# A change to a kernel

A Trainium2 kernel in Tile. Each change is traced through the code before it is run; then its result is given, and at the end why.

## The inputs

From the reference program:

~~~python
D_MODEL = 1024
BATCH = 1
SEQ = 1024
DEPTH = 1
DEC_BATCH = 8
DEC_SEQ = 16
PAST_LEN = 512
CHUNK = 64
MIX_WIDTH = D_MODEL
DN_WIDTH = MIX_WIDTH // 2
DN_HEADS = 4
DN_HEAD_DIM = DN_WIDTH // DN_HEADS
CONV_WIDTH = 4
CONV_CH = 3 * DN_WIDTH
POOL_WIDTH = MIX_WIDTH - DN_WIDTH
POOL_WINDOWS = (2, 4, 8, 16)
POOL_GROUPS = len(POOL_WINDOWS)
POOL_GROUP_DIM = POOL_WIDTH // POOL_GROUPS
POOL_HIST = max(POOL_WINDOWS) - 1
D_FF = 2816
N_IN = 4 * DN_WIDTH + 2 * DN_HEADS + POOL_WIDTH
EPS = 1e-6
kernel_name = "hybrid_deltanet_pool_macaron_step"
_drawn_inputs = setup_inputs
def setup_inputs(seed: int = 0) -> dict:
    key = jax.random.key(seed)
    ks = jax.random.split(key, 24)
    f32 = jnp.float32
    nrm = lambda k, shape, s: jax.random.normal(k, shape, f32) * s
    dt = jnp.exp(jax.random.uniform(ks[10], (DEPTH, DN_HEADS), f32, np.log(1e-3), np.log(1e-1)))
    return {
        "x_prompt": nrm(ks[0], (BATCH, SEQ, D_MODEL), 1.0),
        "x_sample": nrm(ks[1], (DEC_BATCH, DEC_SEQ, D_MODEL), 1.0),
        "state_delta": nrm(ks[2], (DEPTH, DEC_BATCH, DN_HEADS, DN_HEAD_DIM, DN_HEAD_DIM), 0.05),
        "state_conv": nrm(ks[3], (DEPTH, DEC_BATCH, CONV_WIDTH - 1, CONV_CH), 1.0),
        "state_pool": nrm(ks[4], (DEPTH, DEC_BATCH, POOL_HIST, POOL_WIDTH), 1.0),
        "norm_ffn1": 1.0 + nrm(ks[5], (DEPTH, D_MODEL), 0.02),
        "w_ffn1_gate": nrm(ks[6], (DEPTH, D_MODEL, D_FF), D_MODEL ** -0.5),
        "w_ffn1_up": nrm(ks[7], (DEPTH, D_MODEL, D_FF), D_MODEL ** -0.5),
        "w_ffn1_down": nrm(ks[8], (DEPTH, D_FF, D_MODEL), D_FF ** -0.5),
        "norm_mix": 1.0 + nrm(ks[9], (DEPTH, D_MODEL), 0.02),
        "w_in": nrm(ks[11], (DEPTH, D_MODEL, N_IN), D_MODEL ** -0.5),
        "conv_w": nrm(ks[12], (DEPTH, CONV_WIDTH, CONV_CH), CONV_WIDTH ** -0.5),
        "a_log": jnp.log(jax.random.uniform(ks[13], (DEPTH, DN_HEADS), f32, 1.0, 16.0)),
        "dt_bias": dt + jnp.log(-jnp.expm1(-dt)),
        "o_norm": 1.0 + nrm(ks[14], (DEPTH, DN_HEAD_DIM), 0.02),
        "w_pool": nrm(ks[15], (DEPTH, POOL_GROUPS, POOL_GROUP_DIM, POOL_GROUP_DIM), POOL_GROUP_DIM ** -0.5),
        "pool_scale": 1.0 + nrm(ks[16], (DEPTH, POOL_WIDTH), 0.02),
        "w_out": nrm(ks[17], (DEPTH, MIX_WIDTH, D_MODEL), MIX_WIDTH ** -0.5),
        "norm_ffn2": 1.0 + nrm(ks[18], (DEPTH, D_MODEL), 0.02),
        "w_ffn2_gate": nrm(ks[19], (DEPTH, D_MODEL, D_FF), D_MODEL ** -0.5),
        "w_ffn2_up": nrm(ks[20], (DEPTH, D_MODEL, D_FF), D_MODEL ** -0.5),
        "w_ffn2_down": nrm(ks[21], (DEPTH, D_FF, D_MODEL), D_FF ** -0.5),
        "norm_final": 1.0 + nrm(ks[22], (D_MODEL,), 0.02),
    }
def setup_inputs(seed=0):
    import zlib
    import numpy as np
    out = dict(_drawn_inputs(seed))
    spreads = {}
    factors = {'norm_ffn1': 4.562,
     'o_norm': 8.0,
     'pool_scale': 5.667,
     'norm_ffn2': 8.0,
     'norm_final': 2.812}
    for name, (base, spread) in spreads.items():
        noise = np.random.default_rng([zlib.crc32(name.encode()), seed]).standard_normal(out[name].shape)
        drawn = base * np.exp(spread * noise) if base else spread * noise
        out[name] = __import__('jax').numpy.asarray(drawn.astype(out[name].dtype))
    for name, factor in factors.items():
        out[name] = (out[name] * factor).astype(out[name].dtype)
    return out
~~~

## The kernel

This version passes the check below. Parts that the changes do not touch are left out, as marked.

~~~python
from contextlib import ExitStack
import concourse.bass as bass
import concourse.tile as tile
from concourse import mybir
from concourse._compat import with_exitstack
F32 = mybir.dt.float32
F32R = mybir.dt.float32r
AF = mybir.ActivationFunctionType
ALU = mybir.AluOpType
AX = mybir.AxisListType
P = 128
PRIO = 0
D = 1024
KT = D // P
DFF = 2816
NF = DFF // P
SEQ = 1024
NB, NS = 8, 16
TOK = SEQ + NB * NS
# ... lines 20 to 25 stand in the diff
C_E16 = 12 * P
C_IND = C_E16 + 16
C_REC = C_IND + 8
C_END = C_REC + 64
@with_exitstack
def trunk(ctx: ExitStack, tc: tile.TileContext, xin, s0, convst, poolst, cm_in, vec_in, small_in,
          wg1, wu1, wd1, win, wab_in, wpool_in, wout, wg2, wu2, wd2,
          y_out, pdelta, pconv, ppool, sdelta, sconv, spool, x_keep, *g_keep):
    nc = tc.nc
    V, A, G, T, SY = nc.vector, nc.scalar, nc.gpsimd, nc.tensor, nc.sync
    class Products:
        t = 0.0
        def put(self, r, time):
            self.t += time
        def matmul(self, out, lhs, rhs, **k):
            n = 1
            for d in out.shape[1:]:
                n *= d
            self.put(nc.tensor.matmul(out, lhs, rhs, **k),
                     n / 2400 + .003 if lhs.dtype == F32R else max(n, lhs.shape[-1]) / 600)
        def transpose(self, out, lhs, rhs):
            self.put(nc.tensor.transpose(out, lhs, rhs), out.shape[-1] / 1200)
    T = Products()
# ... lines 49 to 55 left out
    def pt(tag, shape=None):
        t = psum.tile([P, 512], F32, tag=tag, name=nm("ps_" + tag))
        return t
# ... lines 59 to 70 left out
    def region(tag, dt=F32):
        return main.tile([P, SIZE[tag]], dt, tag=tag, name=nm(tag))
# ... lines 73 to 75 left out
    def x_new(c):
        X[c] = [region(f"x{c}{i}").rearrange("p (k n) -> p k n", k=KT // 2) for i in range(2)]
# ... lines 78 to 82 left out
    def xk(c, k):
        return X[c][k // 4][:, k % 4, :]
    class Slots:
        def __init__(self):
            self.mem, self.n = {}, {}
        def place(self, t, *items):
            o = 0
            for tag, cols, bufs in items:
                for _ in range(bufs):
                    self.mem.setdefault(tag, []).append(t[:, o:o + cols])
                    o += cols
            assert o <= t.shape[-1], (o, items)
        def get(self, tag, *dims, slot=None):
            ring = self.mem[tag]
            if slot is None:
                slot = self.n.get(tag, 0)
                self.n[tag] = slot + 1
            size = 1
            for d in dims:
                size *= d
            t = ring[slot % len(ring)][:, :size]
            if len(dims) == 2:
                t = t.rearrange("p (a b) -> p a b", a=dims[0])
            if len(dims) == 3:
                t = t.rearrange("p (a b c) -> p a b c", a=dims[0], b=dims[1])
            return t
    W = {}
    pending = []
    def pace(ins, most=1):
        with tc.issue_after(ins):
            for _ in range(min(most, len(pending))):
                pending.pop(0)()
    def weights(raws, splits):
        W.update(raws=raws, splits=splits, i=0)
    def load_unit(src, rows=None, e=None):
        return split_unit(fetch_unit(src, rows), e)
    def fetch_unit(src, rows=None, most=1):
        i = W["i"]
        W["i"] += 1
        m = len(rows) * P if rows else src.shape[-1]
        raw = region(W["raws"][i % len(W["raws"])])[:, :m]
        if rows:
            o = 0
            while o < len(rows):
                n = 1
                while o + n < len(rows) and rows[o + n] == rows[o] + n:
                    n += 1
                ins = SY.dma_start(raw[:, o * P:(o + n) * P], src[:, rows[o] * P:(rows[o] + n) * P]).ins
                o += n
        else:
            ins = SY.dma_start(raw, src).ins
        pace(ins, most)
        return i, raw
    def split_unit(unit, e=None):
        i, raw = unit
        m = raw.shape[-1]
        hi, lo = [region(t, F32R)[:, :m] for t in W["splits"][i % len(W["splits"])]]
        A.copy(hi, raw)
        (e or V).tensor_sub(lo, raw, hi.bitcast(F32))
        return [t.rearrange("p (k c) -> p k c", c=P) for t in (hi, lo)]
# ... lines 143 to 145 left out
    def mm3(out, whi, wlo, mhi, mlo, start, stop):
        T.matmul(out, whi, mhi, start=start, stop=False)
        T.matmul(out, whi, mlo, start=False, stop=False)
        T.matmul(out, wlo, mhi, start=False, stop=stop)
# ... lines 150 to 168 left out
    def rstd_rest(n, accs, r):
        if not isinstance(accs, list):
            accs = [accs]
        at = [min(i, n - P) for i in range(0, n, P)]
        ss = pt("d")[:, :len(at)]
        for i, a in enumerate(at):
            for j, acc in enumerate(accs):
                T.matmul(ss[:, i:i + 1], acc[:, a:a + P], ones[:, 0:1], start=j == 0, stop=j == len(accs) - 1)
        rt = const.tile([P, 4], F32, tag="rt", name=nm("rt"), bufs=3)[:, :len(at)]
        V.tensor_scalar(rt, ss, 1.0 / D, EPS, ALU.mult, ALU.add)
        G.tensor_tensor(rt, rt, mhalf[:, :len(at)], ALU.pow)
        yield
        pr = pt("d")[:, :n]
        for i, a in enumerate(at):
            T.matmul(pr[:, a:a + P], rt[:, i:i + 1].to_broadcast([P, P]), ident, start=True, stop=True)
        A.copy(r, pr)
        return pr
    def rstd_of(c, tmp, r, fast):
        for _ in rstd_parts(c, tmp, r, fast):
            pass
        return r
    def scale_split(c, wi, hi, lo, tiles=range(KT)):
        for k in tiles:
            w = vec[:, wi * 8 + k:wi * 8 + k + 1]
            A.mul(hi[k], xk(c, k), w)
            V.scalar_tensor_tensor(lo[k], xk(c, k), w, hi[k].bitcast(F32), ALU.mult, ALU.subtract)
    def h_tiles(c):
        n = CHUNKS[c][1]
# ... lines 197 to 204 stand in the diff
        def split(name, src):
            t = region(f"B{STEPS.index(name)}", F32R)[:, :8 * N].rearrange("p (s k n) -> p s k n", s=2, k=4)
            A.copy(t[:, 0], src)
            V.tensor_sub(t[:, 1], src, t[:, 0].bitcast(F32))
            op[name] = [[t[:, s, k, :] for k in range(4)] for s in range(2)]
        (l1, l2), (r1, r2) = X[1], X[2]
        for c in (1, 2):
            r = ns.get("r", N)
            for _ in rstd_parts(c, lambda tag: ns.get(tag, 512), r):
                yield
            for k in range(KT):
# ... lines 216 to 270 stand in the diff
            V.tensor_mul(sg, pg, RB)
            A.activation(sg, sg, AF.Silu)
# ... lines 273 to 285 stand in the diff
            A.mul(c3, be, -1.0)
            return c3, sm
        def left_gate(al, g1, g2):
            p1, ga = gs.get("p1", N), pt("b")[:, :N]
            w1 = piece(g1)
            product(al, w1, op["B11"])
            A.copy(p1, al)
            w2 = piece(g2)
            product(ga, w2, op["B21"])
            V.tensor_add(p1, p1, ga)
            A.activation(p1, p1, AF.Silu)
            return p1, w1, w2
        def right_gate(al, sm, g2, c3):
            c2, de = gs.get("c2", N), pt("d")[:, :N]
            product(al, piece(sm), op["T2"], False)
            V.tensor_sub(c2, al, c3)
            product(de, piece(sm, g2), op["B22"])
            V.tensor_add(c2, c2, de)
            A.activation(c2, c2, AF.Silu)
            return c2
        def right_up(f, al, g1, u1, c2, c3):
# ... lines 307 to 317 stand in the diff
        op = {}
        build = operands(wi, op)
        def opening():
            raws = [gs.get("raw", 1024) for _ in range(4)]
            w = [[r[:, i * 512:(i + 1) * 512] for r in raws[2 * f:2 * f + 2] for i in range(2)] for f in range(2)]
            for i, (src, j) in enumerate(((wg, 0), (wu, 0), (wg, 1), (wu, 1))):
                x0[i]()
                SY.dma_start(w[0][j + 2 * (src is wu)], src[0][:, j * 512:(j + 1) * 512])
            SY.dma_start(ident, cm_in[:, :P])
            for src, raw in zip((wg, wu), raws[2:]):
                ins = SY.dma_start(raw, src[1]).ins
            pace(ins, len(pending))
            ps = [(pt("b")[:, :N0], pt("a")[:, :N0]) for _ in range(2)]
            g1, g2, u1, u2 = w[0]
            ws = []
            for i, src in enumerate((g1, u1, g2, u2)):
                scale_split(0, wi, *H, range(2 * i, 2 * i + 1))
                if i % 2 == 0:
                    ws.append(piece(src))
                scale_split(0, wi, *H, range(2 * i + 1, 2 * i + 2))
                if i % 2 == 1:
                    ws.append(piece(src))
                    product(ps[0][0], ws[i - 1], H0[i // 2], i == 1, i == 3)
                    product(ps[0][1], ws[i], H0[i // 2], i == 1, i == 3)
            done = [gated0(f, *ps[f]) for f in range(2)]
# ... lines 343 to 357 left out
        for _ in norm:
            pass
        for f in range(2 if x0 else 0, ahead):
            g1, g2, u1, u2 = load(f)
            pg, pu = pt("b")[:, :N0], pt("a")[:, :N0]
            done = gated0(f, pg, pu)
            product(pg, piece(g1), H0[0], True, False)
            product(pg, piece(g2), H0[1], False, True)
            next(done)
            product(pu, piece(u1), H0[0], True, False)
            next(build, None)
            product(pu, piece(u2), H0[1], False, True)
            next(done)
            next(build, None)
        for _ in build:
            pass
        temps()
        for f in range(ahead, NF):
            g1, g2, u1, u2 = w = load(f)
            c3, sm = fifth(w)
            al = pt("a")[:, :N]
            p1, w1, w2 = left_gate(al, g1, g2)
            pg, pu = pt("b")[:, :N0], pt("c")[:, :N0]
            done = gated0(f, pg, pu)
# ... lines 382 to 393 stand in the diff
        nxt = None
        for f in range(ahead):
            if not nxt:
                w = load(f, 2)
                nxt = w, fifth(w)
            (g1, g2, u1, u2), (c3, sm) = nxt
            al = pt("a")[:, :N]
# ... lines 401 to 445 stand in the diff
        x_new(0)
        x0 = []
        for i in range(2):
            for j in range(2):
                o = i * 4 * N0 + j * 2 * N0
                x0.append(lambda i=i, j=j, o=o: SY.dma_start(
                    X[0][i][:, 2 * j:2 * j + 2, :].rearrange("p k n -> p (k n)"), src[:, o:o + 2 * N0]))
        H = h_tiles(0)
        cs = Slots()
        cs.place(region("A4"), ("sg", N0, 2), ("su", N0, 1), ("rb", N0, 1))
        cs.place(region("A5", F32R), ("go", 2 * N0, 2))
        ns = Slots()
        ns.place(region("A6"), ("nacc", 512, 1), ("nsq", 512, 2))
        RB = cs.get("rb", N0)
        norm = rstd_parts(0, lambda tag: ns.get(tag, 512), RB, True, 4)
        if first:
            for c in (1, 2):
                x_new(c)
                pending.append(lambda c=c: x_dma(c, xin))
        else:
            for t in x0:
                t()
            for c in (1, 2):
                x_dma(c, x_keep, True)
            scale_split(0, wi, *H)
# ... lines 471 to 505 stand in the diff
        n = 2 * CHUNKS[c][1]
        left = list(rows)
        for tag in where:
            t = region(tag, F32R)
# ... lines 510 to 516 stand in the diff
        for i in range(2):
            pending.append(lambda i=i: SY.dma_start(X[c][i].rearrange("p k n -> p (k n)"), dram[:, o + i * n:o + (i + 1) * n]))
    def rest():
        while pending:
# ... lines 521 to 527 stand in the diff
    cm = region("Q")[:, :C_END]
    SY.dma_start(cm, cm_in)
    def cmat(c):
        return cm[:, c:c + P]
    ms.place(region("A4"), ("raw", WIDE, 2), ("ss", 32, 2), ("sss", 32, 2), ("ucar", 60, 1), ("cst", 288, 1))
    ms.place(region("A5"), ("Xs", 768, 1), ("DT", 512, 1), ("MV", 512, 1), ("DTs", P, 1), ("Vns", P, 1))
    ms.place(region("A6"), ("z", WIDE, 1), ("Vc", 64, 1), ("Uc", 64, 1), ("tu", 64, 1), ("wpl", P, 1), ("sso", 1, 8), ("tt", 1, 8),
             ("half", 8, 1), ("small", 8, 1), ("nega", NH, 1), ("cout", 36, 1), ("Xss", 192, 1), ("Vc", 64, 1), ("vn", P, 2),
             ("sc", 120, 2), ("av", 80, 1), ("gm", 32, 1))
    ms.place(region("R2"), ("eglS", 32, 1), ("scout", 288, 1), ("Vcs", 16, 2), ("Ucs", 16, 1), ("tus", 16, 1))
    ms.place(region("R3"), ("big", 1024, 1))
    ms.place(region("B0"), ("k", 640, 1), ("q", 640, 1), ("gate", 640, 2))
    ms.place(region("B6"), ("k", 640, 1), ("q", 640, 1), ("kd", 512, 2), ("r", P, 1), ("rs", P, 1))
    ms.place(region("B1"), ("Vn", 512, 2), ("Tt", 512, 1), ("merge", 512, 1), ("U", 512, 1))
    ms.place(region("B2"), ("U", 512, 1), ("v", 640, 1), ("rstd", 640, 1), ("S", P, 5), ("vns", P, 1))
    ms.place(region("B3", F32R), ("ozh", 640, 1), ("ozl", 640, 1), ("omh", 640, 1), ("oml", 640, 1))
    ms.place(region("B5"), ("vs", 512, 2), ("AT", 512, 2), ("osb", P, 4))
    rb = mt("rstd", 640)
    small = mt("small", 8)
    SY.dma_start(small, small_in)
# ... lines 548 to 569 left out
    R = [mt("big", 512), rb[:, :320], rb[:, 320:]]
    ROWS = ((0, 1, 2, 0), (1, 0, 2, 1))
    def mix_block(blk, hb, extra, zrow):
        chunks = [0] if blk == 0 else [1, 2]
        nu = 4 if blk == 0 else 5
        nt = nu * P
# ... lines 576 to 636 left out
        def project(w, evac):
            whi, wlo = w
            for i, ((o, n), (hi, lo)) in enumerate(zip(offs, H)):
                ps = pt("a")[:, :n]
# ... lines 641 to 654 left out
        def conv_proj(j, h):
            ti = j * 4 + h
            w = load_mix(win[ti], 'qkv'[j])
            raw = mt("raw", WIDE)
# ... lines 659 to 691 left out
        def oz_split(src, hi=None, lo=None, e=None):
            if hi is None:
                hi, lo = mt("ozh", 640), mt("ozl", 640)
# ... lines 695 to 699 left out
        def get(tag, n, *dims):
            return mt(tag, 4, *dims)[:, :n] if n > 1 else mt(tag + "s", 1, *dims)
# ... lines 702 to 765 left out
        def inverse(pw):
            n, Vn, Vc = pw["n"], pw["Vn"], pw["Vc"]
            Xs = get("Xs", n, 192)
# ... lines 769 to 860 left out
        def chain(h, pw, gate):
            n = pw["n"]
            done = []
# ... lines 864 to 902 left out
        def chain_sample(h, pw, gate):
# ... lines 904 to 936 left out
            for j in range(2):
                ps = pt("c")
# ... lines 939 to 956 left out
        def means(g):
            win_ = WINS[g]
            w = load_mix(win[16 + g], 'm')
            raw = mt("raw", WIDE)
# ... lines 961 to 973 left out
            parts = [(raw[:, 0:527].unsqueeze(1), 0, z[:, :512].unsqueeze(1), 512)]
            if blk == 1:
                parts.append((sv, 527, z[:, 512:640].rearrange("p (b t) -> p b t", b=NB), NS))
            for src, base, dst, L in parts:
# ... lines 978 to 984 left out
                sm = cur[:, :, have - L:have]
# ... lines 986 to 992 left out
        def mapped(g, z, wpl):
            for o, n in offs:
                ps = pt("d")[:, :n]
# ... lines 996 to 998 left out
        def part_of(w, h):
# ... lines 1000 to 1032 left out
            if w == "x":
                om[h] = oz_split(mz[h][0][:, :nt], mt("omh", 640), mt("oml", 640), G)
                yield 1.5
            if w == "o":
                oz = oz_split(gt[h][:, :nt])
                yield 1.5
                yield from out_part(h, oz, om[h])
                return 0.5
            if w == "r":
                sq = mt("z", 640)
                for c in (1, 2):
                    rstd_of(c, pair(z2, sq[:, :320], sq[:, 320:]), R[c], True)
                yield 1
        return part_of
    def pair(acc, *sq):
        turn = [0]
        def get(tag):
            if tag == "nacc":
                return acc
            turn[0] += 1
            return sq[turn[0] % 2]
# ... lines 1054 to 1060 stand in the diff
    blocks = {"A": mix_block(0, hb, ahead, lambda g: z2 if g % 2 == 0 else mt("z", WIDE))}
    def second():
        rows = []
        for tag in ("A0", "A1", "A2", "A3", "B4"):
            t = region(tag, F32R)
            rows += [t[:, i * 320:(i + 1) * 320] for i in range(SIZE[tag] // 320)]
        hb = {c: [rows[16 * (c - 1) + 8 * s:16 * (c - 1) + 8 * s + 8] for s in range(2)] for c in (1, 2)}
        for c in (1, 2):
            scale_split(c, 1, *hb[c])
        blocks["B"] = mix_block(1, hb, kept, lambda g: mt("z", WIDE))
        yield 1.5
    kept = {}
    def spill():
        x_dma(0, x_keep, True)
        kept.update(ms_extra(region("x00"), 640))
        xs = region("x01")
        ms.place(xs, ("S8", 1024, 1), ("kds", P, 2), ("vss", P, 2), ("ATs", P, 2), ("Us", P, 2))
# ... lines 1078 to 1087 left out
    after = {n: set() for n in names}
# ... lines 1089 to 1131 left out
    T.t = 0.0
    done, live = {}, {}
    cur = None
    left = list(urgent)
    while left or fill or live or cur:
# ... lines 1137 to 1139 left out
        if cur is None and fill and all(i in done for i in after[fill[0]]):
# ... lines 1141 to 1148 left out
        else:
            raise AssertionError((left[:9], fill[:3]))
        T.t = max(T.t, e[0])
        if e[1] is None:
            e[1] = task(n)
        try:
            lat = next(e[1])
        except StopIteration as stop:
            lat = None
            done[n] = e[0] if stop.value is None else T.t + stop.value * 1.35
        if lat is None:
            if cur and cur[0] == n:
                cur = None
            else:
                del live[n]
        else:
            e[0] = T.t + lat * 1.35
            if cur and cur[0] == n:
                cur[1:] = e
    SY.dma_start(pconv, cout.rearrange("p t j -> p (t j)"))
# ... lines 1169 to 1194 stand in the diff
            x, w = xk(c, k), vec[:, 24 + k:25 + k]
            if k in pool:
                A.mul(x, x, w)
                G.tensor_tensor(x, x, r, ALU.mult)
# ... lines 1199 to 1207 stand in the diff
    r, c = i[:, None], i[None, :]
    same = r // 16 == c // 16
    mats = [r == c, r <= c, r > c, (r <= c) & same, (r > c) & same, same]
    for s in (16, 32, 64):
        mats.append((r // (2 * s) == c // (2 * s)) & (r // s % 2 == 0) & (c // s % 2 == 1))
    out = [m.astype(np.float32) * np.ones((P, P), np.float32) for m in mats]
    out += [-out[5], np.where(out[1] > 0, 0, -1e30).astype(np.float32), np.where(out[3] > 0, 0, -1e30).astype(np.float32)]
    out.append((r % 16 == np.arange(16)[None]).astype(np.float32))
    out.append((r // 16 == np.arange(8)[None]).astype(np.float32))
    rec = np.ones((P, 4, 16), np.float32)
    for g, w in enumerate(WINS):
        for t in range(w):
            rec[:, g, t] = w / min(w, t + 1)
    out.append(rec.reshape(P, 64))
    return np.ascontiguousarray(np.concatenate(out, axis=1))
_OUTS = [("y", (P, KT * TOK)), ("pdelta", (NH, P, P)), ("pconv", (P, 36)), ("ppool", (P, 60)),
         ("sdelta", (NH, P, NB * P)), ("sconv", (P, 12 * NB * 3)), ("spool", (4, P, NB * HIST))]
def kernel(**inputs):
    import numpy as np
    import concourse.bacc as bacc
    from concourse.bass_utils import run_bass_kernel_spmd
    i = {k: np.asarray(v) for k, v in inputs.items()}
    x = np.concatenate([i["x_prompt"].reshape(SEQ, D), i["x_sample"].reshape(NB * NS, D)], axis=0)
# ... lines 1231 to 1237 stand in the diff
    win = cols(np.concatenate([w_in[:, :2048], w_in[:, 2056:]], axis=1))
    wab = w_in[:, 2048:2056].reshape(KT, P, 8).transpose(1, 0, 2).reshape(P, 64)
    vec = np.concatenate(
        [i[n].reshape(KT, P).T for n in ("norm_ffn1", "norm_mix", "norm_ffn2", "norm_final")]
        + [i["conv_w"][0].reshape(4, 12, P).transpose(2, 1, 0).reshape(P, 48)]
        + [i["pool_scale"].reshape(4, P).T, np.full((P, 4), -0.5, np.float32), i["o_norm"].reshape(P, 1)], axis=1)
    small = np.broadcast_to(np.concatenate([i["dt_bias"][0], i["a_log"][0]]), (P, 8))
    wo = i["w_out"][0].reshape(KT, P, D)
    arrays = {
        "xin": xin,
        "s0": i["state_delta"][0].transpose(1, 2, 0, 3).reshape(NH, P, NB * P),
        "convst": i["state_conv"][0].reshape(NB, 3, 12, P).transpose(3, 2, 0, 1).reshape(P, -1),
        "poolst": i["state_pool"][0].reshape(NB, HIST, 4, P).transpose(2, 3, 0, 1).reshape(4, P, -1),
# ... lines 1251 to 1253 left out
        "wg1": cols(i["w_ffn1_gate"][0]), "wu1": cols(i["w_ffn1_up"][0]), "wd1": downs(i["w_ffn1_down"][0]),
        "win": win, "wab": wab,
        "wpool": i["w_pool"][0],
        "wout": np.stack([wo[:NH], wo[:NH - 1:-1]], axis=2).reshape(NH, P, 2, 2, 512).transpose(0, 3, 1, 2, 4).reshape(KT, P, D),
        "wg2": cols(i["w_ffn2_gate"][0]), "wu2": cols(i["w_ffn2_up"][0]), "wd2": downs(i["w_ffn2_down"][0]),
    }
    arrays = {"in_" + k: np.ascontiguousarray(v) for k, v in arrays.items()}
    nc = bacc.Bacc("TRN2", target_bir_lowering=False, num_devices=1, dynamic_dma_scratch_size=4096)
# ... lines 1262 to 1268 stand in the diff
    r = {k: np.asarray(r["out_" + k]) for k, _ in _OUTS}
    y = np.empty((TOK, D), np.float32)
    for o, n in CHUNKS:
        y[o:o + n] = r["y"][:, o * KT:(o + n) * KT].reshape(P, KT, n).transpose(2, 1, 0).reshape(n, D)
    return (
        y[:SEQ].reshape(1, SEQ, D),
        np.ascontiguousarray(y[SEQ:]).reshape(NB, NS, D),
        r["pdelta"].reshape(1, 1, NH, P, P),
        np.ascontiguousarray(r["pconv"].reshape(P, 12, 3).transpose(2, 1, 0)).reshape(1, 1, 3, 1536),
        np.ascontiguousarray(r["ppool"].reshape(P, 4, HIST).transpose(2, 1, 0)).reshape(1, 1, HIST, 512),
        np.ascontiguousarray(r["sdelta"].reshape(NH, P, NB, P).transpose(2, 0, 1, 3)).reshape(1, NB, NH, P, P),
        np.ascontiguousarray(r["sconv"].reshape(P, 12, NB, 3).transpose(2, 3, 1, 0)).reshape(1, NB, 3, 1536),
        np.ascontiguousarray(r["spool"].reshape(4, P, NB, HIST).transpose(2, 3, 0, 1)).reshape(1, NB, HIST, 512),
    )
~~~

## The check

Each version is built for the chip and then run in the instruction-level simulator with its race detector on. The run must end, and the outputs must be finite and agree with the reference within bounds. A version can fail by a data race, a semaphore race, a deadlock, NaN or inf, wrong values, a read of memory that it has not written, or a refusal by the build. The simulator fills memory that was never written with NaN and refuses most reads of bytes that still belong to an earlier tile. Tile gives a tile its slot at its first write; tiles of one tag take their slots in the order in which the code first writes them, while other ready work may be reordered; a deadlock over slots is found when the kernel is built. The race detector takes semaphore waits and drains, with what follows from them, as order. Queue order serves between TensorE's matmuls and transposes, except in the row-tile case below; on another engine it does not order a compute instruction's write after an earlier compute instruction's read, whatever the distance. It also counts as data races, when nothing orders them, two engines on one PSUM bank and 32-partition quadrant, reads included; two matmuls from different row tiles of one tiling mode into one bank and quadrant; and two Pool instructions in which different Q7 cores both read or both write the same 16 partitions, the cores being counted from each operand's start partition. A wait on an engine's compute instruction covers its earlier compute instructions. Most reads of SBUF or PSUM bytes last written under another tensor's name are refused, padding included.

## Change 1, to the kernel above

~~~diff
--- before.py
+++ after.py
@@ -20,6 +20,8 @@
 NH = 4
 EPS = 1e-6
 CHUNKS = [(0, 512), (512, 320), (832, 320)]
+GROUPS = [(0, 4), (4, 3), (7, 4)]
+ORDER = [2 * i + j for p, n in GROUPS for j in range(2) for i in range(p, p + n)]
 HIST = 15
 WINS = (2, 4, 8, 16)
 C_ID, C_TRI, C_STRIL, C_TRIS, C_STRILS, C_BLK, C_M16, C_M32, C_M64, C_NBLK, C_LOW, C_LOWS = [i * P for i in range(12)]
@@ -197,8 +199,52 @@
         t = [region(f"A{i}", F32R).rearrange("p (k n) -> p k n", n=n) for i in range(4)]
         return [[t[2 * j + k // 4][:, k % 4, :] for k in range(KT)] for j in range(2)]
     STEPS = "B11 B21 T2 T1 T3 T4 B22".split()
+    DOWN = "T1 B11 B21 T2 B22 T3 T4".split()
     N = CHUNKS[1][1]
     N0 = CHUNKS[0][1]
+    class Blocks:
+        def __init__(self, ring):
+            self.gs, self.ring, self.n = Slots(), ring, 0
+        def piece(self, *src, more=None):
+            m = src[0].shape[-1]
+            t = region(self.ring[self.n % len(self.ring)], F32R)
+            self.n += 1
+            hi, lo = t[:, :m], t[:, 512:512 + m]
+            if len(src) == 2:
+                t = self.gs.get("s", m)
+                G.tensor_add(t, *src)
+                src = [t]
+            src = src[0]
+            if more:
+                G.tensor_add(more[0], src, more[1])
+            A.copy(hi, src)
+            V.tensor_sub(lo, src, hi.bitcast(F32))
+            return [x.rearrange("p (k c) -> p k c", c=P) for x in (hi, lo)]
+        def product(self, ps, w, hs, start=True, stop=True):
+            (whi, wlo), (hhi, hlo) = w, hs
+            for k in range(len(hhi)):
+                T.matmul(ps, whi[:, k, :], hhi[k], start=start and k == 0, stop=False, skip_group_check=True)
+                T.matmul(ps, whi[:, k, :], hlo[k], start=False, stop=False, skip_group_check=True)
+                T.matmul(ps, wlo[:, k, :], hhi[k], start=False, stop=stop and k == len(hhi) - 1, skip_group_check=True)
+    def combine(l1, l2, r1, r2, put):
+        put("B11", l1)
+        V.tensor_sub(l1, l1, r1)
+        yield
+        put("T1", l1)
+        yield
+        put("B21", l2)
+        V.tensor_sub(r1, r2, r1)
+        yield
+        put("B22", r2)
+        yield
+        V.scalar_tensor_tensor(r2, l1, -1.0, r2, ALU.mult, ALU.subtract)
+        put("T2", r2)
+        yield
+        put("T3", r1)
+        yield
+        V.scalar_tensor_tensor(l2, r2, -1.0, l2, ALU.mult, ALU.subtract)
+        put("T4", l2)
+        yield
     def operands(wi, op):
         ns = Slots()
         ns.place(region("B6"), ("nacc", 512, 1), ("nsq", 512, 2), ("r", 512, 1))
@@ -216,55 +262,37 @@
                 V.scalar_tensor_tensor(xk(c, k), xk(c, k), vec[:, wi * 8 + k:wi * 8 + k + 1], r, ALU.mult, ALU.mult)
                 if k % 4 == 3:
                     yield
-        split("B11", l1)
-        V.tensor_sub(l1, l1, r1)
-        yield
-        split("T1", l1)
-        yield
-        split("B21", l2)
-        V.tensor_sub(r1, r2, r1)
-        yield
-        split("B22", r2)
-        yield
-        V.scalar_tensor_tensor(r2, l1, -1.0, r2, ALU.mult, ALU.subtract)
-        split("T2", r2)
-        yield
-        split("T3", r1)
-        yield
-        V.scalar_tensor_tensor(l2, r2, -1.0, l2, ALU.mult, ALU.subtract)
-        split("T4", l2)
-        yield
+        yield from combine(l1, l2, r1, r2, split)
     def gate_up(wi, wg, wu, gk, H, RB, cs, ahead, norm, x0=None):
-        gs, ring = Slots(), [0]
-        def piece(*src, more=None):
-            t = region(f"O{ring[0] % 7}", F32R)
-            ring[0] += 1
-            hi, lo = t[:, :512], t[:, 512:]
-            if len(src) == 2:
-                t = gs.get("s", 512)
-                G.tensor_add(t, *src)
-                src = [t]
-            src = src[0]
-            if more:
-                G.tensor_add(more[0], src, more[1])
-            A.copy(hi, src)
-            V.tensor_sub(lo, src, hi.bitcast(F32))
-            return [x.rearrange("p (k c) -> p k c", k=4) for x in (hi, lo)]
-        def product(ps, w, hs, start=True, stop=True):
-            for k in range(4):
-                (whi, wlo), (hhi, hlo) = w, hs
-                T.matmul(ps, whi[:, k, :], hhi[k], start=start and k == 0, stop=False, skip_group_check=True)
-                T.matmul(ps, whi[:, k, :], hlo[k], start=False, stop=False, skip_group_check=True)
-                T.matmul(ps, wlo[:, k, :], hhi[k], start=False, stop=stop and k == 3, skip_group_check=True)
+        bl = Blocks([f"O{i}" for i in range(7)])
+        gs, piece, product = bl.gs, bl.piece, bl.product
         def load(f, most=1):
             raws = gs.get("raw", 1024), gs.get("raw", 1024)
             SY.dma_start(raws[0], wg[f])
             pace(SY.dma_start(raws[1], wu[f]).ins, most)
             return [r[:, i * 512:(i + 1) * 512] for r in raws for i in range(2)]
-        def keep(f, c, go, src):
-            A.copy(go[:, 0], src)
-            G.tensor_sub(go[:, 1], src, go[:, 0].bitcast(F32))
-            SY.dma_start(gk[c][f].rearrange("p (s n) -> p s n", s=2), go.bitcast(F32))
+        rows, sums = {}, []
+        def gated(f, c, t):
+            q, i = f // 2, 2 * (c - 1) + f % 2
+            if f < ahead:
+                SY.dma_start(gk[1][q][:, i * N:(i + 1) * N], t)
+                return
+            rows.setdefault(q, {})[i] = t
+            if len(rows[q]) < 4:
+                return
+            def put(name, src):
+                j = DOWN.index(name)
+                go = gs.get("go", 2, N)
+                A.copy(go[:, 0], src)
+                (V if name[0] == "B" else G).tensor_sub(go[:, 1], src, go[:, 0].bitcast(F32))
+                SY.dma_start(gk[2][q - ahead // 2][j].rearrange("p (s n) -> p s n", s=2), go.bitcast(F32))
+            sums.append(combine(*[rows[q][i] for i in range(4)], put))
+        def step():
+            while sums:
+                try:
+                    return next(sums[0])
+                except StopIteration:
+                    sums.pop(0)
         H0 = [[H[s][4 * i:4 * i + 4] for s in range(2)] for i in range(2)]
         def gated0(f, pg, pu):
             sg, su, go = cs.get("sg", N0), cs.get("su", N0), cs.get("go", 2, N0)
@@ -273,13 +301,15 @@
             yield
             V.tensor_mul(su, pu, RB)
             V.tensor_mul(sg, sg, su)
-            keep(f, 0, go, sg)
+            A.copy(go[:, 0], sg)
+            G.tensor_sub(go[:, 1], sg, go[:, 0].bitcast(F32))
+            SY.dma_start(gk[0][f].rearrange("p (s n) -> p s n", s=2), go.bitcast(F32))
             yield
         def temps():
-            gs.place(region("x10"), ("p1", N, 2), ("c2", N, 2))
-            gs.place(region("x11"), ("c3", N, 2), ("sum", 512, 1))
-            for i in range(2):
-                gs.place(region(f"x2{i}", F32R), ("go1", 2 * N, 1), ("go2", 2 * N, 1))
+            gs.place(region("x10"), ("p1", N, 4))
+            gs.place(region("x11"), ("c2", N, 4))
+            gs.place(region("x20", F32R), ("go", 2 * N, 2))
+            gs.place(region("x21"), ("c3", N, 2), ("sum", 512, 1))
         def fifth(w):
             be, sm, c3 = pt("c")[:, :N], gs.get("sum", 512), gs.get("c3", N)
             product(be, piece(w[2], w[3], more=(sm, w[0])), op["T1"])
@@ -307,11 +337,11 @@
             product(al, piece(g1, u1), op["T3"], False)
             V.tensor_sub(c3, c3, al)
             V.tensor_mul(c2, c2, c3)
-            keep(f, 2, gs.get("go2", 2, N), c2)
+            gated(f, 2, c2)
         def left_up(f, al, w4, p1):
             product(al, w4, op["T4"], False)
             V.scalar_tensor_tensor(p1, al, -1.0, p1, ALU.mult, ALU.mult)
-            keep(f, 1, gs.get("go1", 2, N), p1)
+            gated(f, 1, p1)
         gs.place(region("Q"), ("raw", 1024, 1), ("s", 512, 2))
         for i in range(4):
             gs.place(region(f"R{i}"), ("raw", 1024, 1))
@@ -382,12 +412,16 @@
             product(pg, w1, H0[0], True, False)
             product(pg, w2, H0[1], False, True)
             next(done)
+            step()
             c2 = right_gate(al, sm, g2, c3)
+            step()
             product(pu, piece(u1), H0[0], True, False)
+            step()
             right_up(f, al, g1, u1, c2, c3)
             w4 = piece(u2)
             product(pu, w4, H0[1], False, True)
             next(done)
+            step()
             left_up(f, al, w4, p1)
         yield
         last = None
@@ -401,45 +435,152 @@
             p1, _, _ = left_gate(al, g1, g2)
             if last:
                 left_up(last[0], last[1], piece(last[2]), last[3])
+            step()
             c2 = right_gate(al, sm, g2, c3)
+            step()
             if f + 1 < ahead:
                 w = load(f + 1, 2)
                 nxt = w, fifth(w)
             right_up(f, al, g1, u1, c2, c3)
             last = f, al, u2, p1
+            step()
         left_up(last[0], last[1], piece(last[2]), last[3])
-    class Down:
-        def __init__(self, c, wd, home):
-            self.c, self.home = c, home
+    def down0(wd, parts, beside, done):
+        weights(("R0", "R1", "R2"), (("O4", "O5"), ("O6", "O0"), ("O1", "O2")))
+        units = []
+        for j, (home, ask, most) in enumerate(parts):
             fs = list(home)
-            cuts = [(i, fs[i:i + 8]) for i in range(0, NF, 8)]
-            self.units = []
-            for ds in [(0, 1)] + [(d,) for d in range(2, KT)]:
-                self.units += [(d, *cut) for cut in cuts for d in ds]
-            self.next = ((wd[d], cut) for d, _, cut in self.units)
-            self.raw = [fetch_unit(*next(self.next), 0) for _ in W["raws"]]
-        def run(self, beside, done, most=1):
-            c, home, ps = self.c, self.home, {}
-            n = CHUNKS[c][1]
-            beside = iter(beside)
-            for d, at, cut in self.units:
-                whi, wlo = split_unit(self.raw.pop(0))
-                for src in self.next:
-                    self.raw.append(fetch_unit(*src, most))
-                    break
-                if d not in ps:
-                    ps[d] = pt("d")[:, :n]
-                for i, f in enumerate(cut):
-                    mm3(ps[d], whi[:, i, :], wlo[:, i, :], home[f][:, :n], home[f][:, n:], at + i == 0, at + i == NF - 1)
+            at = sum(len(p[0]) for p in parts[:j])
+            cuts = [(i, fs[i:i + 8]) for i in range(0, len(fs), 8)]
+            for d in range(0, KT, 2):
+                pair = (d, d + 1)
+                both = d in (0, KT - 2)
+                us = [(e, i, cut) for i, cut in cuts for e in pair] if both else [(e, i, cut) for e in pair for i, cut in cuts]
+                units += [(j, e, at + i, i, cut, both) for e, i, cut in us]
+        todo = iter(units)
+        def more(most):
+            for j, d, o, i, cut, both in todo:
+                raw.append(fetch_unit(wd[d][:, o * P:(o + len(cut)) * P], most=most))
+                return
+        raw, ps, now = [], {}, -1
+        for _ in W["raws"]:
+            more(0)
+        left = list(units)
+        while left:
+            u = [left.pop(0)]
+            j, d, o, i, cut, both = u[0]
+            if both:
+                u.append(left.pop(0))
+            if j != now:
+                parts[j][1]()
+                now = j
+            home, _, most = parts[j]
+            ws = {}
+            for _, d, *_ in u:
+                ws[d] = split_unit(raw.pop(0))
+                more(most)
+                if i == 0:
+                    ps[d] = pt("d")[:, :N0]
+            for k, f in enumerate(cut):
+                for d, (whi, wlo) in ws.items():
+                    mm3(ps[d], whi[:, k, :], wlo[:, k, :], home[f][:, :N0], home[f][:, N0:], i + k == 0, i + k == len(home) - 1)
+            for d in ws:
                 next(beside, None)
-                if at + len(cut) == NF:
-                    V.scalar_tensor_tensor(xk(c, d), ps[d], 0.5, xk(c, d), ALU.mult, ALU.add)
-                    if done:
+                next(beside, None)
+                if i + len(cut) == len(home):
+                    V.scalar_tensor_tensor(xk(0, d), ps[d], 0.5, xk(0, d), ALU.mult, ALU.add)
+                    if j == len(parts) - 1 and done:
                         done(d)
-            for _ in beside:
-                pass
-    SPLITS = (("O1", "O2"), ("O3", "O4"), ("O5", "O6"))
-    AHEAD = 9
+        for _ in beside:
+            pass
+    def down12(wd, gk, op0, beside, done):
+        bl = Blocks(["O3", "O4", "O0", "O1", "O2"])
+        gs, piece, product = bl.gs, bl.piece, bl.product
+        for tag in ("R0", "R1", "O5", "O6"):
+            gs.place(region(tag), ("raw", 1024, 1))
+        gs.place(region("R2"), ("p1", N, 2), ("c3", N, 1))
+        def temps(tag):
+            for t in ("s", "sum"):
+                gs.mem.pop(t, None)
+            gs.mem["c3"] = gs.mem["c3"][:1]
+            gs.place(region(tag), ("s", 512, 2), ("sum", 512, 1), ("c3", N, 1))
+        ops = {0: op0}
+        def ask(g, tags):
+            q, n = GROUPS[g]
+            op = ops[g] = {}
+            for j, (name, tag) in enumerate(zip(DOWN, tags)):
+                t = region(tag, F32R)
+                op[name] = [[t[:, (2 * k + s) * N:(2 * k + s + 1) * N] for k in range(n)] for s in range(2)]
+                for k in range(n):
+                    pending.append(lambda t=t, j=j, k=k: SY.dma_start(
+                        t[:, 2 * k * N:2 * (k + 1) * N].bitcast(F32), gk[2][q - AHEAD // 2 + k][j]))
+        def load(g, d, most):
+            q, n = GROUPS[g]
+            o, m = 2 * q * P, n * P
+            raws = gs.get("raw", 2 * m), gs.get("raw", 2 * m)
+            SY.dma_start(raws[0], wd[d][:, o:o + 2 * m])
+            pace(SY.dma_start(raws[1], wd[d + 4][:, o:o + 2 * m]).ins, most)
+            return [r[:, i * m:(i + 1) * m] for r in raws for i in range(2)]
+        def fifth(g, d, w):
+            be, sm, c3 = pt("c")[:, :N], gs.get("sum", w[0].shape[-1]), gs.get("c3", N)
+            product(be, piece(w[2], w[3], more=(sm, w[0])), ops[g]["T1"], True, False)
+            A.mul(c3, be, -0.5)
+            G.tensor_add(xk(2, d + 4), xk(2, d + 4), c3)
+            return be, sm
+        def add(c, d, ps, by=0.5):
+            V.scalar_tensor_tensor(xk(c, d), ps, by, xk(c, d), ALU.mult, ALU.add)
+        def ended(g, c, d):
+            if g == len(GROUPS) - 1 and done:
+                done(c, d)
+        def left_low(g, d, al, a22):
+            product(al, piece(a22), ops[g]["T4"], False)
+            add(1, d + 4, al, -0.5)
+            ended(g, 1, d + 4)
+        temps("Q")
+        units = [(g, d) for g in range(len(GROUPS)) for d in range(4)]
+        nxt = last = None
+        ask(1, ["A5", "A0", "A1", "A2", "A3", "A4", "A6"])
+        for u, (g, d) in enumerate(units):
+            if not nxt:
+                w = load(g, d, 6)
+                nxt = w, fifth(g, d, w)
+            (a11, a12, a21, a22), (be, sm) = nxt
+            op = ops[g]
+            al, ga, p1 = pt("a")[:, :N], pt("b")[:, :N], gs.get("p1", N)
+            product(al, piece(a11), op["B11"])
+            A.mul(p1, al, 0.5)
+            G.tensor_add(xk(1, d), xk(1, d), p1)
+            product(ga, piece(a12), op["B21"])
+            next(beside, None)
+            if last:
+                left_low(*last)
+            if u == 4:
+                ask(2, [f"B{i}" for i in range(7)])
+            product(al, piece(sm), op["T2"], False)
+            add(1, d, ga)
+            ended(g, 1, d)
+            add(2, d, al)
+            product(be, piece(sm, a12), op["B22"], False)
+            add(2, d, be)
+            ended(g, 2, d)
+            next(beside, None)
+            if u + 1 < len(units):
+                g2, d2 = units[u + 1]
+                if g2 == 2 and g == 1:
+                    temps("A5")
+                w = load(g2, d2, 6 if g2 == 0 else 10)
+                if g2 != g:
+                    rest()
+                nxt = w, fifth(g2, d2, w)
+            product(al, piece(a11, a21), op["T3"], False)
+            add(2, d + 4, al, -0.5)
+            ended(g, 2, d + 4)
+            next(beside, None)
+            last = g, d, al, a22
+        left_low(*last)
+        for _ in beside:
+            pass
+    AHEAD = 8
     def half_step(wi, wg, wu, gk):
         first = wi == 0
         src = xin if first else x_keep
@@ -471,35 +612,43 @@
         run = gate_up(wi, wg, wu, gk, H, RB, cs, AHEAD, norm, x0 if first else None)
         next(run)
         homes.clear()
-        rows = list(range(AHEAD, NF)) + list(range(AHEAD))
-        fetch(1, gk, rows[:18], *[f"A{i}" for i in range(6)])
+        fetch(0, gk[0], ORDER[:14], *[f"A{i}" for i in range(7)])
         for _ in run:
             pass
-        fetch(1, gk, rows[18:], "A6", "B0")
-    def downs(wd, gk, src, done=lambda c: None, after=lambda c: ()):
-        weights(("R1", "R2", "R0"), SPLITS)
-        rows = list(range(NF))
-        d1 = Down(1, wd, homes[1])
-        x_new(1)
-        fetch_x(1, src)
         rest()
-        fetch(0, gk, rows[:14], *[f"B{i}" for i in range(1, 7)], "x20", "x21")
-        d1.run((), done(1))
+    def downs(wd, gk, src, done0=None, after=lambda c: (), done12=None):
+        op0, stage = {}, []
+        def first():
+            for q in range(AHEAD // 2):
+                t = region(f"x{1 + q // 2}{q % 2}")
+                SY.dma_start(t, gk[1][q])
+                stage.append([t[:, i * N:(i + 1) * N] for i in range(4)])
+            for i, name in enumerate(DOWN):
+                t = region(f"B{i}", F32R)
+                op0[name] = [[t[:, (2 * k + s) * N:(2 * k + s + 1) * N] for k in range(4)] for s in range(2)]
+        def sums():
+            for q in range(AHEAD // 2):
+                def put(name, src):
+                    hi, lo = [op0[name][s][q] for s in range(2)]
+                    A.copy(hi, src)
+                    V.tensor_sub(lo, src, hi.bitcast(F32))
+                yield from combine(*stage[q], put)
+        home = dict(homes[0])
+        homes.clear()
+        second = {f: None for f in ORDER[14:]}
+        def ask():
+            fetch(0, gk[0], ORDER[14:], "A0", "A1", "A2", "A3")
+            second.update(homes[0])
+            rest()
+            for c in (1, 2):
+                x_new(c)
+                fetch_x(c, src)
+        down0(wd, [(home, first, 0), (second, ask, 2)], sums(), done0)
         rest()
-        fetch(0, gk, rows[14:], "A0", "A1", "A2", "A3")
-        d0 = Down(0, wd, homes[0])
-        fetch(2, gk, rows[:4], "B0")
-        d0.run(after(1), done(0), 2)
-        rest()
-        fetch(2, gk, rows[4:], "B1", "B2", "B3", "B4", "B5")
-        d2 = Down(2, wd, homes[2])
-        x_new(2)
-        fetch_x(2, src)
-        for _ in range(4):
-            pending.pop(0)()
-        d2.run(after(0), done(2), 4)
-        for _ in after(2):
-            pass
+        down12(wd, gk, op0, iter(after(0)), done12)
+        ends = [iter(after(c)) for c in (2, 1)]
+        while ends:
+            ends = [e for e in ends if next(e, e) is not e]
     homes = {}
     def fetch(c, gk, rows, *where):
         out = homes.setdefault(c, {})
@@ -510,7 +659,7 @@
             for i in range(min(SIZE[tag] // n, len(left))):
                 f = left.pop(0)
                 out[f] = t[:, i * n:(i + 1) * n]
-                pending.append(lambda f=f: SY.dma_start(out[f].bitcast(F32), gk[c][f]))
+                pending.append(lambda f=f: SY.dma_start(out[f].bitcast(F32), gk[f]))
         assert not left
     def fetch_x(c, dram):
         o, n = CHUNKS[c][0] * KT, KT // 2 * CHUNKS[c][1]
@@ -521,7 +670,7 @@
             pending.pop(0)()
     half_step(0, wg1, wu1, g_keep)
     downs(wd1, g_keep, xin)
-    weights(("R1", "R0", "O0"), SPLITS)
+    weights(("R0", "R1", "O5"), (("O2", "O3"), ("O4", "O6"), ("O0", "O1")))
     ms = Slots()
     mt = ms.get
     WIDE = HIST + 512 + NB * (HIST + NS)
@@ -1054,7 +1203,7 @@
         return get
     hb = {0: h_tiles(0)}
     scale_split(0, 1, *hb[0])
-    rstd_of(0, pair(mt("raw", 512), mt("raw", 512), mt("Xs", 512)), R[0], False)
+    rstd_of(0, pair(mt("raw", 512), mt("raw", 512), mt("z", 512)), R[0], False)
     ahead = region("B4")
     z2 = ahead[:, 1536:]
     ahead = ms_extra(ahead, 512)
@@ -1169,26 +1318,29 @@
     SY.dma_start(sconv, scout.rearrange("p t b j -> p (t b j)"))
     SY.dma_start(ppool, ucar.rearrange("p g t -> p (g t)"))
     half_step(2, wg2, wu2, g_keep)
-    nt = Slots()
-    nt.place(region("Q"), ("nacc", 512, 1), ("nsq", 512, 1), ("r", 512, 2))
+    nt = {}
     squares = {}
-    def square(c):
-        def add(d):
-            n = CHUNKS[c][1]
-            t = nt.get("nsq" if d else "nacc", n)
-            A.activation(t, xk(c, d), AF.Square)
-            if not d:
-                squares[c] = t
-            elif c == 2 and d == KT - 1:
-                squares[c] = [squares[c], t]
-            else:
-                V.tensor_add(squares[c], squares[c], t)
-        return add
+    def square(c, d):
+        n = CHUNKS[c][1]
+        if not squares:
+            nt[0] = Slots()
+            nt[0].place(region("R3"), ("nacc", 512, 1), ("nsq", 512, 1))
+        if c and 1 not in nt:
+            nt[1] = nt[2] = Slots()
+            nt[1].place(region("A0"), ("nacc", N, 2), ("nsq", N, 4))
+        t = nt[c].get("nsq" if c in squares else "nacc", n)
+        A.activation(t, xk(c, d), AF.Square)
+        if c not in squares:
+            squares[c] = [t]
+        elif c and d == KT - 1:
+            squares[c].append(t)
+        else:
+            V.tensor_add(squares[c][0], squares[c][0], t)
     def final(c):
         o, n = CHUNKS[c]
-        r = nt.get("r", n)
-        last = c == 2
+        last = c > 0
         pool = (2, 5) if last else (1, 4, 7)
+        r = nt[c].get("nsq", n)
         pr = yield from rstd_rest(n, squares[c], r)
         yield
         for k in range(KT):
@@ -1199,9 +1351,8 @@
             else:
                 V.scalar_tensor_tensor(x, x, w, pr if last else r, ALU.mult, ALU.mult)
             (A if last and k in pool else SY).dma_start(y_out[:, o * KT + k * n:o * KT + (k + 1) * n], x)
-            if not last:
-                yield
-    downs(wd2, g_keep, x_keep, square, final)
+            yield
+    downs(wd2, g_keep, x_keep, lambda d: square(0, d), final, square)
 def _const():
     import numpy as np
     i = np.arange(P)
@@ -1231,7 +1382,7 @@
     xT = x.T.reshape(KT, P, TOK)
     xin = np.concatenate([xT[:, :, o:o + n].transpose(1, 0, 2).reshape(P, KT * n) for o, n in CHUNKS], axis=1)
     def downs(w):
-        return w.reshape(NF, P, KT, P).transpose(2, 1, 0, 3).reshape(KT, P, NF * P)
+        return w.reshape(NF, P, KT, P)[ORDER].transpose(2, 1, 0, 3).reshape(KT, P, NF * P)
     def cols(w):
         return w.reshape(KT, P, -1, P).transpose(2, 1, 0, 3).reshape(-1, P, KT * P)
     w_in = i["w_in"][0]
@@ -1262,7 +1413,9 @@
     args = [nc.dram_tensor(k, v.shape, mybir.dt.from_np(v.dtype), kind="ExternalInput").ap() for k, v in arrays.items()]
     args += [nc.dram_tensor("out_" + k, s, F32, kind="ExternalOutput").ap() for k, s in _OUTS]
     args.append(nc.dram_tensor("x_keep", (P, KT * TOK), F32, kind="Internal").ap())
-    args += [nc.dram_tensor(f"g_keep{c}", (NF, P, 2 * n), F32, kind="Internal").ap() for c, (_, n) in enumerate(CHUNKS)]
+    n0, n = CHUNKS[0][1], CHUNKS[1][1]
+    args += [nc.dram_tensor(f"g_keep{i}", shape, F32, kind="Internal").ap()
+             for i, shape in enumerate([(NF, P, 2 * n0), (4, P, 4 * n), (NF // 2 - 4, 7, P, 2 * n)])]
     with tile.TileContext(nc) as tc:
         trunk(tc, *args)
     r = run_bass_kernel_spmd(nc, [arrays], core_ids=[0]).results[0]
~~~

### Trace

1. Hunks in order.
- `GROUPS`, `ORDER`: permute the 22 hidden rows on the host and in chunk 0.
- `Blocks`, `combine`: `piece`/`product` generalised to width `m`; the Winograd sums become a generator.
- `gate_up`: `keep` becomes `gated`/`step`; writes `gk[1]` (raw) and `gk[2]` (split sums); `p1`, `c2` get 4 slots, `go` 2.
- `down0`, `down12` replace `Down`; tags R0–R2, O0–O6, Q, A*, B*; PSUM a, b, c, d.
- `AHEAD` 9 to 8; `fetch(0, gk[0], ORDER[:14], A0..A6)`; new `downs`.
- Mix: new weight rings; `"Xs"` becomes `"z"` in `rstd_of`.
- `square`/`final` use R3 and A0; DRAM shapes change.

2. Indices. `ORDER` = 0,2,4,6,1,3,5,7 | 8,10,12,9,11,13 | 14,16,18,20,15,…,21. Group 0 loads columns 0–1024, group 1 1024–1792 (m=384), group 2 1792–2816; evens are the first half, odds the second. `gk[2]` has 7 pairs; `ask(1)` reads 0–2, `ask(2)` reads 7−4+k = 3–6. `gated` writes `q - 4` for q=4..10, in range. `gk[1][q]` is 4N=1280 wide, filled by i=0..3 for f<8.

3. Algebra. With `combine(*rows[q])`: l1=even c1, l2=odd c1, r1=even c2, r2=odd c2. T1=l1−r1, T2=−T1−r2, T3=r2−r1, T4=−T2−l2. al=a11·l1; x1[d] gets 0.5(al+a12·l2), correct. With sm=a21+a22+a11, be=(a21+a22)T1: al+sm·T2+be+(sm+a12)r2 = a11·l1 − a11·T1 + a12·r2 = a11·r1+a12·r2, correct. x2[d+4] gets −0.5[be+al+sm·T2+(a11+a21)T3] where the bracket is −a22·r2 − a21·r1, correct. x1[d+4]: previous al = a11·l1 − sm(T1+r2) + (a11+a21)(r2−r1) = −(a21+a22)l1 + a22·r1 − a22·r2; adding a22·T4 = a22(l1−r1+r2−l2) gives −a21·l1 − a22·l2; times −0.5, correct.

4. PSUM written-bits. `be` opens with `start=True`; c3 is read, then `product(be, …, False)` adds. The next `pt("c")` is taken in `fifth` after `add(2, d, be)`, so `be` is finished. `al` of unit u−1 is still open when unit u starts its own `al`: two live "a" tiles. The last `gate_up` loop also has `left_gate(al…)` before `left_up(last…)`, so two slots likely exist. In `down0`, `both` opens two "d" tiles; the old `[(0, 1)]` units held two open. They are separate tiles, hence separate banks; the Trainium skill, PSUM page, says `first_mm` clears bits only in its own bank.

5. Slot lifetimes in `gate_up` (aliased slots, so program order decides). Pair q=4 completes at the end of f=9 (`left_up`); `p1` slots 0,1 and `c2` slots 0,1. `combine` has 7 yields. f=10 gives four `step()`s: B11, T1, B21, B22; it writes `p1` slot 2, `c2` slot 2. f=11 writes slot 3 and steps T2, T3, T4; the fourth step hits `StopIteration` and pops. f=12 overwrites slot 0 after all reads. Last pair q=10 (f=20,21, gets 12,13, slots 0,1): second loop f=0 writes `p1` get 14 (slot 2), steps 3; f=1 slot 3, steps 3 more (T3 done); f=2 `left_gate` writes `p1` slot 0 (l1, last read at T2), step emits T4 reading l2 (slot 1) and r2 (`c2` slot 1), then `right_gate` writes `c2` slot 0. `p1` slot 1 is written at f=3, after T4. Safe.

6. Sizes. x10: 4·320=1280, the region holds 4·320. x21: 640+512=1152. R2: 960≤1024. Q: 1024+512+320=1856, below the 2048 placed earlier. A regions hold 4·512=2048: two rows of 1024 each, so 14 rows fit A0–A6 and 8 fit A0–A3; `ask(1)` needs 6·320=1920. B holds 8N=2560 for n=4. A0 in `square`: 1920.

7. Slot order in `down0`. Part 0: 14 rows, cuts 8+6; part 1: 8 rows. The second `fetch` retakes A0–A3 in `ask`, emitted after all part-0 matmuls. x10–x21: `first` retakes them after the temps; `ask` calls `x_new` at the start of part 1. Are all `sums()` reads emitted by then? It needs 28 steps; part 0 has 16 units × 2 `next(beside)` = 32. Done. The 4 pending x DMAs get drained by `more(2)` or `rest()`. B0–B6 are retaken after the last product of `gate_up`.

8. Slot order in `down12`. `ask(1)` queues 21 DMAs; loads with `most` 6 (u=0 twice, u=1, u=2) drain 24, `rest()` closes it. `ask(2)` at u=4 comes after `left_low` of group 0's last unit, the last read of old B6 (T4). Its DMAs are emitted from the load in u=4 onward. `temps("A5")` at u=7: A5 holds group 1's T1, last read in `fifth(1,3)` at u=6. New A5 is first written in `fifth(2,0)`; the later `piece(a11, a21)` uses the new `s`. `c3` ring: slot 0 in R2, slot 1 new; always written before read. `region("A5")` default F32 is used by Pool and Act only.

9. Raw ring, 4 slots (R0,R1,O5,O6). Unit u uses gets 2u, 2u+1; a22 lies in `raws[1]`. `left_low(last)` for u−1 is emitted in unit u before `load(u+1)`, which overwrites u−1's slots. Read precedes write in program order; Tile tracks the WAR inside each tile. `sum` has one slot; both uses of `sm` precede the next `fifth`.

10. Final norm. R3: `nacc` plus one `nsq`; `final(0)` takes `r` from `nsq` after the squares are summed. A0 is retaken at u=8 at `ended(2,1,0)`. Old A0 is group 1's B11, last read at u=7; group 1's T4 is in A6. For c=1,2, calls run d,d+4 order: per unit c1[d+4 prev], c1 d, c2 d, c2 d+4. First call takes `nacc` (slots 0,1). d=7 is the last for each chunk: c2 d=7 at u=11, c1 d=7 in the closing `left_low`. `nsq` gets: 14 in all, c2[7] is get 12 (slot 0), c1[7] get 13 (slot 1). `final(2)` r is get 14 (slot 2), `final(1)` get 15 (slot 3); no overwrite. Is each square taken after its last add? x1[d]: after `add(1,d,ga)`; x2[d]: after both adds; x2[d+4]: c3 in `fifth` precedes. Yes.

11. PSUM "d" in the interleaved finals. Order: ss2, ss1, pr2, pr1. ss tiles release once `rt` is computed, so with two slots pr2 and pr1 each take one; nothing else takes "d" afterwards. `final(0)` runs beside `down12`, which does not use "d". The bank reads of `pr` by Act and Vector are same-tile accesses that Tile serialises.

12. Operand legality. Pool adds touch SBUF only (`c3`, `p1`, `xk`); the Trainium skill, PSUM page, forbids Pool on PSUM, and `A.mul` does the evacuation. Each `add` has one PSUM input. DMAs into F32R tiles go through `.bitcast(F32)`, no cast. `gk` DRAM reads follow their writes in program order.

13. Mix. The `"z"` slot is WIDE≥512 in A6, retaken after group 1's T4. Rings R0,R1,O5 and O pairs are retaken after `down12`; R2, R3 stay with `ms`. The mix lines and `SIZE` are left out.

14. Weighing. No certain fault was found. The riskiest new access is the `p1` ring reuse across the last pair, closed by the `step()` after `left_up` at f=2 emitting T4 before slot 1 is rewritten at f=3. Residual risk: a slot deadlock in the retaken regions, or accuracy of the Winograd down product. Forecast: it passes.

Verdict before the run: it passes the check (chance of passing: 72 in 100).

### Result

The version passed the check. It also gave the right result on a Trainium2 chip.

## Why change 1 passed

A near version read memory that it had not written, or went out of bounds:

~~~text
RuntimeError: Attempt to read data for sbuf tensor A2_483_5191 (id: 314) accessed memory that's potentially conflicting with
  - A2_318_3588 (line 74, id: 189)
~~~

From that version to this one:

~~~diff
--- before.py
+++ after.py
@@ -640,4 +640,5 @@
             fetch(0, gk[0], ORDER[14:], "A0", "A1", "A2", "A3")
             second.update(homes[0])
+            rest()
             for c in (1, 2):
                 x_new(c)
~~~

The weakest place is `ask` in `downs`. `fetch` only names new tiles and appends its DMAs to `pending`; none is emitted until `pace` or `rest()` pops it. The rule comes from the code and the message: a tile on a reused slot that is read before its first write still holds an earlier tile's bytes, and the simulator refuses most such reads, this one included.

`ORDER[14:]` is 8 rows, each 1024 wide. That is two per region if an A region holds 2048 (`SIZE` is not printed; the message fits this). Part 1 opens with `both` for d=0,1: two `more(most)` calls with `most` 2, then matmuls over all 8 rows.

Without `rest()`, only 4 DMAs are out by then: rows 14, 16, 18, 20, in A0 and A1. The fifth row, 15, lies in A2 and `mm3` reads it unwritten. That matches "A2_483_5191 … conflicting with A2_318_3588". The older tile is likely the A2 of `fetch(0, gk[0], ORDER[:14], …)`.

With `rest()` after `second.update(homes[0])`, all 8 DMAs precede the first read, and Tile can order the matmuls after them. The part-0 rows are out before `down0`: the eight `load(f, 2)` calls of the last `gate_up` loop can pop 16, and the `rest()` that ends `half_step` would drain any left over. On a chip the near version would likely multiply stale rows (not run).

The trace in hindsight. The forecast was right, but the deciding line went unnamed. Step 7 came closest: it checked that A0–A3 are retaken after the part-0 matmuls and that the x DMAs drain. It never asked who emits the 8 row DMAs before part 1 reads them; the `rest()` inside `ask` does. Step 14 ranked the `p1` ring as riskiest instead.

One claim in step 8 is false: the new A5 is not used by Pool and Act only. In `piece`, `V.tensor_sub(lo, src, hi.bitcast(F32))` also reads the `s` and `sum` slots placed there. This did not affect the outcome.

Steps 4 and 11 inferred the PSUM slot counts, step 6 inferred `SIZE`, and step 13 rested on left-out mix lines. The result settles both doubts of step 14: the build found no slot deadlock, and the Winograd down product met the bounds.

To carry over. Where a change defers DMAs through a queue such as `pending`, count how many are popped before the first instruction that reads each new tile. A tile named by `fetch` is unwritten until its DMA is emitted, so find the `rest()` or enough `pace` pops ahead of that read.
